# A change to a kernel

A Trainium2 kernel in raw Bass. Each change is traced through the code before it is run; then its result is given, and at the end why.

## The inputs

From the reference program:

~~~python
D_MODEL = 1024
BATCH = 1
SEQ = 256
DEPTH = 1
N_MOD = 6
EPS = 1e-6
GM_CHUNK = 128
GM_HEAD = 128
GM_GROUPS = D_MODEL // GM_HEAD
GM_WIDTH = GM_GROUPS * GM_HEAD
SSM_INNER = 2 * D_MODEL
SSM_HEAD_DIM = 64
SSM_HEADS = SSM_INNER // SSM_HEAD_DIM
SSM_GROUPS = 8
SSM_STATE = 128
SSM_CONV = 4
SSM_CHUNK = 128
CONV_DIM = SSM_INNER + 2 * SSM_GROUPS * SSM_STATE
D_FF = 4 * D_MODEL
IN_SIZES = (GM_WIDTH, GM_WIDTH, SSM_INNER, CONV_DIM, SSM_HEADS, D_MODEL, D_MODEL)
IN_WIDTH = sum(IN_SIZES)
DEPTH_2 = 2
N_MIXERS = 3
D_FF_2 = 2816
LN_EPS = 1e-5
DEEPNORM_ALPHA = (2 * DEPTH_2) ** 0.25
DEEPNORM_BETA = (8 * DEPTH_2) ** -0.25
A_HEADS = 8
A_HEAD_DIM = D_MODEL // A_HEADS
MOBA_BLOCK = 256
MOBA_TOPK = 3
MOBA_Q_CHUNK = 32
REL_BUCKETS = 32
REL_MAX_EXACT = REL_BUCKETS // 2
REL_MAX_DIST = 128
POOL_WINDOWS = (2, 4, 8, 16)
POOL_GROUP = D_MODEL // len(POOL_WINDOWS)
C_HEADS = 4
C_HEAD_DIM = D_MODEL // C_HEADS
C_CONV = 4
C_CHUNK = 64
_drawn_inputs = setup_inputs
def setup_inputs(seed=0):
    out = dict(first_inputs(seed))
    for name, value in second_inputs(seed + 1).items():
        if name != "x":
            out[name + "_2"] = value
    return out
def setup_inputs(seed=0):
    import zlib
    import numpy as np
    out = dict(_drawn_inputs(seed))
    spreads = {}
    factors = {'b_mod': 3.4,
     'gm_norm_w': 22.004,
     'gm_bs': 4.761,
     'conv_b': 8.0,
     'd_skip': 6.682,
     'ssm_norm_w': 6.571,
     'rel_bias_2': 4.799}
    for name, (base, spread) in spreads.items():
        noise = np.random.default_rng([zlib.crc32(name.encode()), seed]).standard_normal(out[name].shape)
        drawn = base * np.exp(spread * noise) if base else spread * noise
        out[name] = jnp.asarray(drawn.astype(out[name].dtype))
    for name, factor in factors.items():
        out[name] = (out[name] * factor).astype(out[name].dtype)
    return out
~~~

## The kernel

This version passes the check below. Parts that the changes do not touch are left out, as marked.

~~~python
import concourse.bass as bass
from concourse import mybir
from contextlib import ExitStack
F32 = mybir.dt.float32
F32R = mybir.dt.float32r
ACT = mybir.ActivationFunctionType
ALU = mybir.AluOpType
AX = mybir.AxisListType
P = 128
T = 256
TT = T // P
D = 1024
# ... lines 13 to 27 left out
SSM_GROUPS = 8
# ... lines 29 to 115 left out
PAIRS = 2 * SSM_GROUPS
# ... lines 117 to 131 left out
def two_blocks(nc, panels, x_in, c_in, cols_in, heads_in, ws_in, bs_in, wdt_in, rel_in, onehot_in, inv_in,
               skew, cum_rows, out):
    ctx = ExitStack()
    with ctx:
# ... lines 136 to 141 left out
        XS = sb("XS", [P, KD, 2, T])
# ... lines 143 to 167 left out
        v_nat = sb("v_nat", [P, KD, TT, P], F32, sgu)
# ... lines 169 to 191 left out
        dtv = sb("dtv", [P, 5, TT, 32], F32, phase)
# ... lines 193 to 213 left out
        v_tok = sb("v_tok", [P, TT, D], F32, attn)
# ... lines 215 to 229 left out
        banks = ctx.enter_context(nc.psum_tensor("banks", [P, 2 * BANKS, CHUNK], F32))
# ... lines 231 to 242 left out
        S = {n: sem(n) for n in (
# ... lines 244 to 248 left out
            "wdt_hi wdt_lo dt_raw dt_y dt_exp dt_one dt_ln dt_ea dt_a bs_clear bs_rounded bs_split y_log cum_done cum_got cum_copied cum_stored decay_gaps "
# ... lines 250 to 331 left out
        def run(eng, s, split, take_up):
            kb, n, kind = STAGES[s][1:4]
            if kb == 8:
                def body(g, u, turn):
# ... lines 336 to 339 left out
                    elif last:
# ... lines 341 to 364 left out
        def _(sp):
# ... lines 366 to 372 left out
            for q in range(RAW, len(PLAN) + RAW):
# ... lines 374 to 376 left out
                elif name == "mod":
# ... lines 378 to 396 left out
        def _(pool):
# ... lines 398 to 415 left out
            pool.wait_ge(S["bs_clear"], 1)
            pool.dma_start(bs[0:1, :], bs_in).then_inc(S["ws_loaded"], 16)
            pool.dma_start(bs[32:33, :], bs_in).then_inc(S["ws_loaded"], 16)
            pool.wait_ge(S["rev_copied"], HEADS // 2)
            pool.wait_ge(S["rev_other"], HEADS // 2)
            pool.dma_start(skew.rearrange("q (h t) -> q h t", t=BIAS_COLS), rev[:, :, :]).then_inc(S["rev_stored"], 16)
            pool.wait_ge(S["ws_loaded"], 48)
            pool.affine_select(out=ws[:, :, :], in_=ws[:, :, :], compare_op=ALU.is_ge, fill=0.0, base=0,
                               pattern=[[0, KD], [1, P]], channel_multiplier=-1).then_inc(S["ws_masked"], 1)
            pool.tensor_copy(ones_r[:, :], ones[0:33, :]).then_inc(S["bs_rounded"], 1)
            pool.tensor_copy(bs_r[:, :], bs[:, :]).then_inc(S["bs_rounded"], 1)
            pool.wait_ge(S["bs_rounded"], 2)
            pool.tensor_tensor(bs_r[32:33, :], bs[32:33, :], bs_r[32:33, :], ALU.subtract).then_inc(S["bs_split"], 1)
            pool.wait_ge(S["bs_split"], 1)
            pool.wait_ge(S["squares"], 2 * KD)
            pool.tensor_tensor(sq[:, 0:4, :], sq[:, 0:4, :], sq[:, 4:8, :], ALU.add).then_inc(S["v_folded"], 1)
            pool.wait_ge(S["v_folded"], 1)
            pool.tensor_tensor(sq[:, 0:2, :], sq[:, 0:2, :], sq[:, 2:4, :], ALU.add).then_inc(S["v_folded"], 1)
            def gating(m):
                pool.wait_ge(S["y_skip"], m + 1)
                pool.tensor_tensor(xbc[:, m, :], xbc[:, m, :], z_t[:, m, :], ALU.mult).then_inc(S["y_gated"], 1)
                pool.wait_ge(S["y_gated"], m + 1)
                if m >= 4:
                    pool.wait_ge(S["y_sums"], m // 2 - 1)
                pool.tensor_tensor(sq[:, m % 4, :], xbc[:, m, :], xbc[:, m, :], ALU.mult).then_inc(S["y_sq"], 1)
            def squares_added(g):
                at = 2 * (g % 2)
                pool.wait_ge(S["y_sq"], 2 * (g + 1))
                pool.tensor_tensor(sq[:, at, :], sq[:, at, :], sq[:, at + 1, :], ALU.add).then_inc(S["y_added"], 1)
            def y_lo(g):
                two = slice(2 * g, 2 * g + 2)
                pool.wait_ge(S["y_hi"], g + 1)
                pool.tensor_tensor(YB[:, two, 1, :], xbc[:, two, :], YB[:, two, 0, :], ALU.subtract)\
                    .then_inc(S["y_lo"], 1)
            def rows_in(n):
                pair = cum_rows[2 * n:2 * n + 2, :].rearrange("(o h) t -> o (h t)", o=1)
                pool.dma_start(rows[:, n % ROW_SLOTS, :], pair.to_broadcast([P, 6 * P])).then_inc(rows_landed[n % ROW_SLOTS], 16)
            pool.wait_ge(S["cum_copied"], 1)
            pool.dma_start(cum_rows, cum_row[:, :]).then_inc(S["cum_stored"], 16)
            pool.wait_ge(S["cum_stored"], 16)
            for n in range(ROW_SLOTS):
                rows_in(n)
            pool.wait_ge(S["mod_turned"], len(MOD_ORDER))
            pool.memset(causal, 1.0).then_inc(S["causal_clear"], 1)
            pool.wait_ge(S["causal_clear"], 1)
            diagonal = causal.rearrange("p (a i) -> p a i", i=P)[:, 0:3:2, :]
# ... lines 462 to 478 stand in the diff
            for g in range(4, SSM_GROUPS):
                y_lo(g)
            pool.wait_ge(half_used, 2 * FIRST_PANEL[INDEX["out"]])
            row = HEADS * BIAS_COLS - 1
            skewed = skew.rearrange("q n -> (q n)")[P - 1:P - 1 + P * row].rearrange("(q n) -> q n", n=row)
            for h in range(HEADS):
                pool.dma_start(near[:, h, :], skewed[:, h * BIAS_COLS:h * BIAS_COLS + T]).then_inc(S["near_loaded"], 16)
            def add_first_group(n):
                k = n - 2
                done = BANKS * SUMMED_AHEAD.index(NORMED[k])
                pool.wait_ge(taken, FIRST_GROUP[INDEX[NORMED[k]]] + 1)
                pool.wait_ge(S["squares"], KD * n + BANKS)
                pool.wait_ge(S["stat_sums"], n)
                total = part[:, :, :]
                for b in range(1, 5):
                    if b > 1:
                        pool.wait_ge(S["norm_part"], done + b - 1)
                    if b >= BANKS:
                        pool.wait_ge(S["squares"], KD * n + b + 1)
                    pool.tensor_tensor(total, XS[:, 0, :, :] if b == 1 else total, XS[:, b, :, :], ALU.add)\
                        .then_inc(S["norm_part"], 1)
            pool.wait_ge(half_used, 2 * FIRST_PANEL[INDEX["ff1"]])
            pool.dma_start(inv[:, :, :], inv_in).then_inc(S["inv_loaded"], 16)
            add_first_group(3)
            for i in range(6):
                if NORMED[i + 2] in SUMMED_AHEAD:
                    add_first_group(4 + i)
                if NORMED[i + 2] == "down2":
                    pool.wait_ge(half_used, 2 * FIRST_PANEL[INDEX["pool_in"]])
                    pool.memset(pu[:, :, 0:PAD], 0.0).then_inc(S["pads_clear"], 1)
                    pool.memset(pw[:, :, 0:PAD], 0.0).then_inc(S["pads_clear"], 1)
                if i < 5:
                    pool.wait_ge(S["norm_lo"], KD * (4 + i))
                for m in range(KD if i < 5 else 0):
                    at = COLS["ln_b"] + KD * i + m
                    pool.tensor_scalar(xb[:, m, :], xb[:, m, :], cols[:, at:at + 1], None, ALU.add)\
                        .then_inc(S["norm_x"], 1)
        @block.tensor
        def _(pe):
            def products(group_u, q, panel_slot, operand, k, starts, stops, chunks=range(4), ready=None, rounded=None, each=None,
                         blocks=range(BANKS)):
                def product(b, c):
                    acc = banks[:, BANKS * group_u + b, 0:T]
                    at = c * CHUNK + b * P
                    kk = k + c - chunks[0]
# ... lines 524 to 543 left out
                if each is not None:
                    pe.wait_ge(panel_lo, 2 * q + 1)
                    for b in blocks:
                        for c in range(4):
# ... lines 548 to 552 left out
                            elif c == 3:
# ... lines 554 to 726 left out
            def dt_projection():
                pe.wait_ge(S["wdt_lo"], 1)
                for t in range(TT):
# ... lines 730 to 742 left out
            def v_turned(j):
# ... lines 744 to 746 left out
                for m in (2 * j, 2 * j + 1):
                    for t in range(TT):
                        last = pe.transpose(banks[:, 5 + j % 3, (m % 2 * TT + t) * P:(m % 2 * TT + t + 1) * P],
# ... lines 750 to 752 left out
            def v_mixed(j):
# ... lines 754 to 757 left out
                whole = banks[:, MIX_BANK[j], :].rearrange("p (m t i) -> p m t i", m=2, t=TT)
                biases = bs_r[:, 2 * j * P:(2 * j + 2) * P].rearrange("q (m i) -> q m i", m=2)
                pe.matmul(whole, ones_r[:, :], biases.unsqueeze(2).to_broadcast([33, 2, TT, P]), start=True, stop=False)
                for m in (2 * j, 2 * j + 1):
                    for t in range(TT):
# ... lines 763 to 765 left out
            def running_sums():
                a_v = dtv[:, 3, :, :]
                pe.wait_ge(S["dt_a"], 1)
                pe.wait_ge(S["sgu_y"], 4)
                pe.matmul(banks[:, 5, 0:32], tri[:, :], a_v[:, 0, :], start=True, stop=True)
                pe.matmul(banks[:, 5, 32:64], ones[:, :], a_v[:, 0, :], start=True, stop=False)
                pe.matmul(banks[:, 5, 32:64], tri[:, :], a_v[:, 1, :], start=False, stop=True)
                pe.matmul(banks[0:32, 6, 0:P], a_v[:, 0, :], tri[:, :], start=True, stop=True)
                second = banks[0:32, 6, P:3 * P].rearrange("q (a i) -> q a i", a=2)
                pe.matmul(second, a_v[:, 0, :], ones[:, :].unsqueeze(1).to_broadcast([P, 2, P]), start=True, stop=False)
                pe.matmul(second, a_v[:, 1, :], tri[:, :].unsqueeze(1).to_broadcast([P, 2, P]),
# ... lines 777 to 817 left out
                    running_sums()
            B = xbc[:, 16:24, :]
            C = xbc[:, 24:32, :]
            def scores_and_tokens(g):
                if g:
                    pe.wait_ge(S["cb_copied"], g)
                pe.matmul(banks[:, 6, 0:T], B[:, g, 0:P], C[:, g, :], start=True, stop=True)
                pe.matmul(banks[:, 6, T:3 * P], B[:, g, P:T], C[:, g, P:T], start=True, stop=True)\
                    .then_inc(S["cb_done"], 1)
                if g:
                    pe.wait_ge(S["xdt_done"], 2 * g)
                for t in range(TT):
                    for m in range(2):
                        last = pe.transpose(banks[:, 4, (2 * t + m) * P:(2 * t + m + 1) * P],
                                            xbc[:, 2 * g + m, t * P:t * P + P], ident[:, :])
                last.then_inc(S["xt_done"], 1)
            def head_outputs(n):
                g = n // 2
                pe.wait_ge(S["m_done"], n + 1)
                pe.wait_ge(S["xdt_done"], 2 * (g + 1))
                if n >= 2:
                    pe.wait_ge(S["y_skip"], n - 1)
                m_of = decay(n)
                for r in range(2):
                    to = banks[HP * r:HP * r + HP, output_bank(n), 0:T]
                    cut = slice((n % 2 * 2 + r) * HP, (n % 2 * 2 + r + 1) * HP)
                    pe.matmul(to, xdt(g, 0)[:, cut], m_of[:, r * 3 * P:r * 3 * P + T], start=True, stop=False)
                    last = pe.matmul(to[:, P:T], xdt(g, 1)[:, cut], m_of[:, r * 3 * P + T:(r + 1) * 3 * P],
                                     start=False, stop=True)
                last.then_inc(S["y_done"], 1)
            def group_sums(g):
                pe.wait_ge(S["y_added"], g + 1)
                if g:
                    pe.wait_ge(S["y_var"], g)
                pe.matmul(banks[:, 3, 0:T], gmean_w[:, :], sq[:, 2 * (g % 2), :], start=True, stop=True)\
                    .then_inc(S["y_sums"], 1)
            pe.wait_ge(S["cum_copied"], 1)
            pe.wait_ge(S["cum_got"], 1)
            pe.wait_ge(S["mod_taken"], 12)
            pe.wait_ge(S["silu_done"], SSM_GROUPS - 1)
            for n in range(PAIRS):
                if n == 8:
                    pe.wait_ge(S["silu_done"], SSM_GROUPS)
                if n % 2 == 0:
                    scores_and_tokens(n // 2)
                for q, half in fill_halves(n):
# ... lines 864 to 871 stand in the diff
                if n == 1:
                    pe.wait_ge(S["y_skip"], PAIRS - 1)
# ... lines 874 to 881 stand in the diff
            stats(2, False, "out")
            busy_border("out")
            stage_k8("ff1", H, norm_block(1), hi_block(1))
            stage_long("ff2", HH, 32, operand_of("ff1", 4))
            stats(3, False, "ff2")
            busy_border("ff2")
            norm = [4]
            def feed_forward(i):
                stage_k8(f"gu{i}", H, norm_block(norm[0] - 2), hi_block(norm[0] - 2))
                stage_long(f"down{i}", HH, 22, operand_of(f"gu{i}", 2))
                stats(norm[0], True, f"down{i}")
                if i < 3:
                    busy_border(f"down{i}")
                norm[0] += 1
            feed_forward(0)
            stage_k8("qk", H, norm_block(norm[0] - 2), hi_block(norm[0] - 2))
            def value_half(g, p, half):
                q = FIRST_PANEL[INDEX["vals"]] + 2 * g + p
                pe.wait_ge(panel_lo, 2 * q + half + 1)
                if p == 0 and half == 0:
                    pe.wait_ge(taken, FIRST_GROUP[INDEX["att_out"]] - 1 + g)
                for t in range(TT):
                    to, tokens = banks[:, value_bank(g, t), :], slice(t * P, t * P + P)
                    for c in (2 * half, 2 * half + 1):
                        k, w = 4 * p + c, slice(c * CHUNK, c * CHUNK + CHUNK)
                        pe.matmul(to, H[:, k, 0, tokens], w_lo[:, q % SPLIT, w], start=k == 0, stop=False)
                        pe.matmul(to, H[:, k, 1, tokens], w_hi[:, q % SPLIT, w], start=False, stop=False)
                        last = pe.matmul(to, H[:, k, 0, tokens], w_hi[:, q % SPLIT, w], start=False, stop=k == KD - 1)
                last.then_inc(half_used, 1)
            def out_half(g, p, half):
                q = FIRST_PANEL[INDEX["att_out"]] + 2 * p + g
                pe.wait_ge(panel_lo, 2 * q + half + 1)
                for b in range(BANKS):
                    acc = banks[:, FAR + b, 0:T] if g else banks[:, NEAR + b // 2, b % 2 * T:b % 2 * T + T]
                    for c in (2 * half, 2 * half + 1):
                        k, at = 4 * p + c, c * CHUNK + b * P
                        if b == 0:
                            pe.wait_ge(S["o_lo"], k + 1)
                        pe.matmul(acc, w_lo[:, q % SPLIT, at:at + P], AO[:, k, 0, :],
                                  start=k == 0 and (g == 1 or b % 2 == 0), stop=False)
                        pe.matmul(acc, w_hi[:, q % SPLIT, at:at + P], AO[:, k, 1, :], start=False, stop=False)
                        last = pe.matmul(acc, w_hi[:, q % SPLIT, at:at + P], AO[:, k, 0, :], start=False,
                                         stop=k == KD - 1 and (g == 1 or b % 2 == 1))
                last.then_inc(half_used, 1)
            def att_scores(h):
                if h == 0:
# ... lines 928 to 1001 left out
        def _(act):
# ... lines 1003 to 1147 left out
            def logs_and_roots():
# ... lines 1149 to 1151 left out
                act.activation(dtv[:, 0, :, :], dtv[:, 0, :, :], ACT.Exp).then_inc(S["dt_exp"], 1)
# ... lines 1153 to 1156 left out
            def dt_log():
                act.wait_ge(S["dt_one"], 1)
                act.activation(dtv[:, 0, :, :], dtv[:, 0, :, :], ACT.Ln).then_inc(S["dt_ln"], 1)
# ... lines 1160 to 1183 left out
                    conv_silu(owed)
                    owed = None
                if ends and name == "v":
                    v_squares(g, 0)
                    v_squares(g, 1)
                if ends and name == "xbc":
                    owed = GROUP_ORDER["xbc"].index(g)
                if after == ("u", 1, 1):
                    logs_and_roots()
                if after == ("z", 0, 0):
                    dt_log()
                if after == ("z", 1, 0):
                    sgu_rounded(0)
                    sgu_rounded(1)
                if after == ("z", 1, 1):
                    sgu_rounded(2)
                    sgu_rounded(3)
            conv_silu(owed)
            def decay_gaps(n):
                act.wait_ge(rows_landed[n % ROW_SLOTS], 16 * (n // ROW_SLOTS) + 16)
                for r in range(2):
                    h = 2 * n + r
                    for t, (at, size) in enumerate(((0, T), (T, P))):
                        gaps = rows[:, n % ROW_SLOTS, 3 * P * r + at:3 * P * r + at + size]
                        act.activation(gaps, gaps, ACT.Relu, bias=dtv[:, 4, t, h:h + 1], scale=-1.0)\
                            .then_inc(S["decay_gaps"], 1)
            def decays(n):
                act.wait_ge(S["decay_gaps"], 4 * (n + 1))
                if n < 2:
                    act.wait_ge(S["silu_done"], SSM_GROUPS - 1 + n)
                if n >= 2:
                    act.wait_ge(S["y_done"], n - 1)
                act.activation(decay(n), rows[:, n % ROW_SLOTS, :], ACT.Exp, scale=-1.0).then_inc(S["exp_done"], 1)
            def y_roots(first, count):
                act.wait_ge(S["y_var"], first + count)
                at = first % 4
                if first == 0:
                    act.preload_act_table_set("natural_log_exp_and_others")
                act.activation(st[:, at:at + count, :], st[:, at:at + count, :], ACT.Ln).then_inc(S["y_log"], count)
                act.wait_ge(S["y_log"], first + count)
                act.activation(st[:, at:at + count, :], st[:, at:at + count, :], ACT.Exp, scale=-0.5)\
                    .then_inc(S["y_root"], count)
            def y_hi(g):
                act.wait_ge(S["y_f"], 2 * (g + 1))
                act.activation(YB[:, 2 * g:2 * g + 2, 0, :], xbc[:, 2 * g:2 * g + 2, :], ACT.Copy).then_inc(S["y_hi"], 1)
            act.wait_ge(S["sgu_lo"], 4)
# ... lines 1230 to 1237 stand in the diff
                    name, g, p = DENSE[q]
                    if p == 1 and half == 1 and name in ("gate_a", "gate_b"):
                        for h in range(2):
                            evict(gate_a if name == "gate_a" else gate_b, ACT.Tanh, name, g, h, 0.5)
                if n == 11:
                    y_roots(0, 4)
                if n >= 13:
                    y_hi(n - 13)
            y_hi(3)
            y_roots(4, 2)
            for q in range(AT["branch_ssm", 0, 0], len(DENSE)):
                name, g, p = DENSE[q]
                n = q - AT["branch_ssm", 0, 0]
                for half in range(2):
                    split_half(q + SPLIT, half)
                for half in range(2):
                    if p == 3:
                        view = MX[:, BANKS * g + 2 * half:BANKS * g + 2 * half + 2, 0, :]
                        act.wait_ge(S["mix_sum"], 2 * g + half + 1)
                        act.activation(view, ev8[:, BANKS * g + 2 * half:BANKS * g + 2 * half + 2, :], ACT.Copy, scale=0.5)\
                            .then_inc(operand_hi, 1)
                if n in (2, 3):
                    y_roots(4 + n, 1)
                if n in HIDDEN_BEHIND:
                    y_hi(4 + HIDDEN_BEHIND.index(n))
            stage("out", squares_post)
            border_root(2, False, "out")
            norm_rounded(1, ev8, mod[:, 24:32], "out")
            stage("ff1", relu2_post)
            stage("ff2", squares_post)
            border_root(3, False, "ff2")
            norm_rounded(2, xb, None, "ff2")
            norms = [3]
            def layer_norm(stage_name, last=False):
                border_root(norms[0] + 1, True, stage_name)
                at = COLS["ln_b"] + KD * (norms[0] - 3)
                if not last:
                    norm_rounded(norms[0], xb, cols[:, at:at + KD], stage_name)
                else:
                    for m in range(KD):
                        act.wait_ge(S["norm_y"], KD * norms[0] + m + 1)
                        act.activation(xb[:, m, :], xb[:, m, :], ACT.Identity, bias=cols[:, at + m:at + m + 1])\
                            .then_inc(S["norm_x"], 1)
                norms[0] += 1
            def feed_forward(i, last=False):
                load_table(ACT.Silu)
# ... lines 1284 to 1303 left out
            for i in range(14):
# ... lines 1305 to 1308 left out
                if i in (3, 7):
                    for t in range(TT):
# ... lines 1311 to 1372 left out
        def _(vec):
# ... lines 1374 to 1417 left out
            def glu_post(s, g, G):
                vec.wait_ge(activated, before("activated", s) + g + 1)
                vec.scalar_tensor_tensor(ev[:, G, 0:2, :], ev[:, G, 0:2, :], 0.5,
                                         banks[:, BANKS * G + 2:BANKS * G + BANKS, 0:T], ALU.mult, ALU.mult)\
                    .then_inc(taken, 1)
                lo_into(HH[:, 0:22, :, :], 2)(s, g, G)
            def relu2_post(s, g, G):
                vec.wait_ge(activated, before("activated", s) + g + 1)
                vec.tensor_tensor(ev[:, G, :, :], group_banks(G), ev[:, G, :, :], ALU.mult).then_inc(taken, 1)
                lo_into(HH[:, :, :, :])(s, g, G)
            def deep_x(m, e):
                return vec.scalar_tensor_tensor(xb[:, m, :], xb[:, m, :], ALPHA, e, ALU.mult, ALU.add)
            def gated_x(col):
                def new_x(m, e):
                    return vec.scalar_tensor_tensor(xb[:, m, :], e, mod[:, col + m:col + m + 1], xb[:, m, :],
                                                    ALU.mult, ALU.add)
# ... lines 1434 to 1480 left out
            def variance(n, mean, eps, stage=None):
# ... lines 1482 to 1489 left out
                elif stage in NORMED:
# ... lines 1491 to 1496 left out
            def apply_norm(k, dest, scale, bias, stage_name, mean=False, operand=True):
                def scaled(m):
                    if mean:
                        vec.wait_ge(S["norm_centred"], KD * (k - 3) + m + 1)
                    vec.scalar_tensor_tensor(dest[:, m, :], xb[:, m, :], scale[:, m:m + 1], st[:, 2, :], ALU.mult,
                                             ALU.mult).then_inc(S["norm_y"], 1)
# ... lines 1503 to 1528 left out
            def mod_sums(j, p):
# ... lines 1530 to 1534 left out
                for c in range(4):
                    weights, by = raw[:, q % RAW, c * CHUNK:c * CHUNK + CHUNK], c_r[:, 4 * p + c, 0:1]
                    if c == 0 and p == 0:
                        step(vec.tensor_scalar(to, weights, by, None, ALU.mult))
                    elif c < 3:
                        step(vec.scalar_tensor_tensor(to, weights, by, to, ALU.mult, ALU.add))
                    else:
                        vec.scalar_tensor_tensor(to, weights, by, to, ALU.mult, ALU.add).then_inc(S["mod_summed"], 1)
# ... lines 1543 to 1552 left out
            def x_scaled(m):
                vec.scalar_tensor_tensor(ev8[:, m, :], xb[:, m, :], mod[:, KD + m:KD + m + 1], st[:, 2, :], ALU.mult,
                                         ALU.mult).then_inc(S["norm_y"], 1)
# ... lines 1556 to 1561 left out
                    if m is not None:
                        x_scaled(m)
                    if m != blocks[0]:
                        x_rest(blocks[-1] if m is None else m - 1)
            vec.memset(tiny[:, :], 1.0).then_inc(S["tiny_set"], 1)
            vec.wait_ge(S["rel_loaded"], 32)
            vec.wait_ge(S["rel_masked"], 1)
            vec.tensor_copy(rel_r[:, 0, :], rel[:, :]).then_inc(S["rel_hi"], 1)
            vec.tensor_copy(onehot_r[:, :], onehot[:, :]).then_inc(S["rel_split"], 1)
            vec.wait_ge(S["rel_hi"], 1)
            vec.tensor_tensor(rel_r[:, 1, :], rel[:, :], rel_r[:, 0, :], ALU.subtract).then_inc(S["rel_split"], 1)
            for h in range(1, HEADS, 2):
                vec.wait_ge(S["rev_done"], h + 1)
                vec.tensor_copy(rev[:, h, :], banks[:, 2, :]).then_inc(S["rev_other"], 1)
            vec.wait_ge(S["squares"], KD)
            step(vec.tensor_tensor(sq[:, 0:4, :], sq[:, 0:4, :], sq[:, 4:8, :], ALU.add))
            vec.tensor_tensor(sq[:, 0:2, :], sq[:, 0:2, :], sq[:, 2:4, :], ALU.add).then_inc(S["x_folded"], 1)
            vec.wait_ge(S["params_loaded"], 16)
            mod_rowed(2)
            variance(0, False, EPS, "x")
            inverse_root(0)
            mod_rowed(0)
            mod_column(2)
            vec.wait_ge(S["mod_taken"], 1)
            x_scaled(0)
            x_scaled(1)
            mod_column(0)
            vec.wait_ge(S["mod_taken"], 2)
            split_half(0, 0)
            x_rest(0)
            x_rest(1)
            split_half(0, 1)
            x_normed(range(2, BANKS))
            split_half(1, 0)
            split_half(1, 1)
            vec.wait_ge(S["wdt_hi"], 1)
            vec.tensor_tensor(wdt_r[:, :, 1, :], wdt[:, :, :], wdt_r[:, :, 0, :], ALU.subtract).then_inc(S["wdt_lo"], 1)
            split_half(2, 0)
            split_half(2, 1)
            mod_rowed(3)
            mod_sums(1, 0)
            mod_sums(1, 1)
            mod_column(3)
            split_half(3, 0)
            mod_column(1)
            vec.wait_ge(S["mod_taken"], 4)
# ... lines 1608 to 1614 stand in the diff
                step(vec.tensor_copy(scratch, raw_dt[:, :, 1, :]))
                step(vec.tensor_tensor(y_v, raw_dt[:, :, 0, :], scratch, ALU.add))
                step(vec.tensor_tensor(y_v, y_v, heads[:, 0, :].unsqueeze(1).to_broadcast([P, TT, 32]), ALU.add))
                vec.scalar_tensor_tensor(scratch, y_v, -1.0, y_v, ALU.mult, ALU.min).then_inc(S["dt_y"], 1)
                vec.wait_ge(S["dt_y"], 1)
                vec.engine_nop().then_inc(S["dt_got"], 1)
            def dt_plus_one():
                vec.wait_ge(S["dt_exp"], 1)
                vec.tensor_scalar(scratch, scratch, 1.0, None, ALU.add).then_inc(S["dt_one"], 1)
            def dt_and_a():
                vec.wait_ge(S["dt_ln"], 1)
                step(vec.scalar_tensor_tensor(dt_v, y_v, 0.0, scratch, ALU.max, ALU.add))
                vec.wait_ge(S["dt_ea"], 1)
                vec.scalar_tensor_tensor(a_v, dt_v, -1.0, ea[:, :].unsqueeze(1).to_broadcast([P, TT, 32]),
# ... lines 1629 to 1635 stand in the diff
                for m in range(KD):
                    at = COLS["gm_norm"] + m
                    vec.scalar_tensor_tensor(v_t[:, m, :], v_t[:, m, :], cols[:, at:at + 1], st[:, 2, :], ALU.mult,
                                             ALU.mult).then_inc(S["sgu_vn"], 1)
            def sgu_gated(j):
                two = slice(2 * j, 2 * j + 2)
                vec.wait_ge(S["sgu_mix"], j + 1)
                mixed = banks[:, (6, 7, 5, 6)[j], :].rearrange("p (m t) -> p m t", m=2)
                vec.tensor_tensor(u_t[:, two, :], mixed, u_t[:, two, :], ALU.mult).then_inc(S["sgu_y"], 1)
            def sgu_rest(j):
                two = slice(2 * j, 2 * j + 2)
                vec.wait_ge(S["sgu_hi"], j + 1)
                vec.tensor_tensor(YA[:, two, 1, :], u_t[:, two, :], YA[:, two, 0, :], ALU.subtract).then_inc(S["sgu_lo"], 1)
            def other_taps(g, h):
                n = GROUP_ORDER["xbc"].index(g)
                bank = PLAN_BANKS["xbc", g][h]
                for tap in range(CONV - 2, -1, -1):
                    back = CONV - 1 - tap
                    if back == 1:
                        vec.wait_ge(S["conv_first"], BANKS * n + 2 * h + 2)
                    else:
                        vec.wait_ge(S["conv_tap"], 2 * (CONV - 2) * n + (CONV - 2) * h + back - 1)
                    for b in (2 * h, 2 * h + 1):
                        w = COLS["conv_w"] + CONV * (BANKS * g + b) + tap
                        last = vec.scalar_tensor_tensor(ev[:, n % 2, b, back:T], banks[:, bank, b % 2 * T:b % 2 * T + T - back],
                                                        cols[:, w:w + 1], ev[:, n % 2, b, back:T], ALU.mult, ALU.add)
                    last.then_inc(S["conv_tap"] if tap else half_taken["xbc"], 1)
            turned = 4
            for q in range(AT["u", 0, 0], FILL):
                name, g, p = DENSE[q]
                after = (name, g, p)
                place = PLAN.index(after)
                if after == ("z", 0, 0):
                    dt_plus_one()
                if after == ("z", 1, 0):
                    sgu_gated(0)
                    sgu_gated(1)
                if after == ("z", 1, 1):
                    sgu_gated(2)
                    sgu_gated(3)
                for half in range(2):
                    split_half(q + SPLIT, half)
                    if name == "xbc" and p == 1:
                        other_taps(g, half)
                    if half == 0 and turned < 12 and PLAN.index(("mod", MOD_ORDER[turned], 1)) < place:
                        mod_column(MOD_ORDER[turned])
# ... lines 1682 to 1701 left out
            def decayed_scores(n):
# ... lines 1703 to 1705 left out
                vec.tensor_tensor(two, two, cb[:, n // 2 % 2, :].unsqueeze(1).to_broadcast([P, 2, 3 * P]),
                                  ALU.mult).then_inc(S["m_done"], 1)
            def causal_scores(g):
# ... lines 1709 to 1711 left out
                vec.tensor_tensor(cb[:, g % 2, :], banks[:, 6, 0:3 * P], causal, ALU.mult).then_inc(S["cb_copied"], 1)
            def tokens_times_dt(g):
# ... lines 1714 to 1716 left out
                for t in range(TT):
                    vec.tensor_tensor(xdt(g, t).rearrange("p (h d) -> p h d", h=4),
                                      banks[:, 4, t * T:t * T + T].rearrange("p (h d) -> p h d", h=4),
                                      dtv[:, 2, t, 4 * g:4 * g + 4].unsqueeze(2).to_broadcast([P, 4, HP]),
                                      ALU.mult).then_inc(S["xdt_done"], 1)
            def skip(m):
                at = COLS["d_skip"] + m
                vec.wait_ge(S["y_done"], m + 1)
                vec.scalar_tensor_tensor(xbc[:, m, :], xbc[:, m, :], cols[:, at:at + 1], banks[:, output_bank(m), 0:T],
                                         ALU.mult, ALU.add).then_inc(S["y_skip"], 1)
            def y_variance(g):
                vec.wait_ge(S["y_sums"], g + 1)
                if g >= 4:
                    vec.wait_ge(S["y_f"], 2 * (g - 3))
                vec.tensor_scalar(st[:, g % 4, :], banks[:, 3, 0:T], EPS, None, ALU.add).then_inc(S["y_var"], 1)
            def y_normed(g):
                vec.wait_ge(S["y_root"], g + 1)
                for m in (2 * g, 2 * g + 1):
                    at = COLS["ssm_norm"] + m
                    vec.scalar_tensor_tensor(xbc[:, m, :], xbc[:, m, :], cols[:, at:at + 1], st[:, g % 4, :],
                                             ALU.mult, ALU.mult).then_inc(S["y_f"], 1)
            def half_banks(stage, g, h):
                return banks[:, PLAN_BANKS[stage, g][h], :].rearrange("p (b t) -> p b t", t=T)
            def bank_ready(stage, g, h, panels):
                if h == 0:
                    vec.wait_ge(first_bank_done, DENSE_ORDER.index((stage, g)) + 1)
                else:
                    vec.wait_ge(half_used, 2 * AT[stage, g, panels - 1] + 2)
            def gate_times(g, h):
                two = slice(BANKS * g + 2 * h, BANKS * g + 2 * h + 2)
                vec.wait_ge(half_taken["gate_a"], taken_count("gate_a", g, h))
                bank_ready("branch_gm", g, h, 2)
                vec.scalar_tensor_tensor(gate_a[:, two, :], gate_a[:, two, :], 1.0, half_banks("branch_gm", g, h),
                                         ALU.add, ALU.mult).then_inc(half_taken["branch_gm"], 1)
            def mixed(g, h):
                two = slice(BANKS * g + 2 * h, BANKS * g + 2 * h + 2)
                vec.wait_ge(half_taken["gate_b"], taken_count("gate_b", g, h))
                bank_ready("branch_ssm", g, h, 4)
                vec.scalar_tensor_tensor(ev8[:, two, :], gate_b[:, two, :], 1.0, half_banks("branch_ssm", g, h),
                                         ALU.add, ALU.mult).then_inc(half_taken["branch_ssm"], 1)
                vec.wait_ge(half_taken["branch_ssm"], 2 * g + h + 1)
                vec.tensor_tensor(ev8[:, two, :], ev8[:, two, :], gate_a[:, two, :], ALU.add).then_inc(S["mix_sum"], 1)
            def mixed_rest(g, h):
                two = slice(BANKS * g + 2 * h, BANKS * g + 2 * h + 2)
                vec.wait_ge(operand_hi, 2 * g + h + 1)
                vec.scalar_tensor_tensor(MX[:, two, 1, :], ev8[:, two, :], 0.5, MX[:, two, 0, :], ALU.mult, ALU.subtract)\
                    .then_inc(operand_lo, 1)
# ... lines 1764 to 1771 stand in the diff
                if n >= 5 and n % 2:
                    y_variance((n - 5) // 2)
                decayed_scores(n)
                for q, half in fill_halves(n):
                    split_half(q + SPLIT, half)
                    name, g, p = DENSE[q]
                    if p == 1 and half == 1 and name == "branch_gm":
                        for h in range(2):
                            gate_times(g, h)
                if n >= 12:
                    y_normed(n - 12)
            skip(PAIRS - 2)
            skip(PAIRS - 1)
            for q in range(AT["branch_ssm", 0, 0], len(DENSE)):
                name, g, p = DENSE[q]
                n = q - AT["branch_ssm", 0, 0]
                if n in (2, 3):
                    y_variance(4 + n)
                for half in range(2):
                    if p == 3:
                        mixed(g, half)
                    else:
                        split_half(q + SPLIT, half)
                if n in HIDDEN_BEHIND:
                    y_normed(4 + HIDDEN_BEHIND.index(n))
                if p == 3:
                    for half in range(2):
                        split_half(q + SPLIT, half)
                        mixed_rest(g, half)
            stage_x("out", gated_x(16))
            variance(2, False, EPS, "out")
            apply_norm(1, ev8, mod[:, 32:40], mod[:, 24:32], "out")
            stage("ff1", relu2_post)
            stage_x("ff2", gated_x(40))
            variance(3, False, EPS, "ff2")
            apply_norm(2, xb, cols[:, COLS["final"]:COLS["final"] + KD], None, "ff2")
            norms = [3]
            def layer_norm(stage_name, i, last=False):
                k = norms[0]
                at = KD * i
                variance(k + 1, True, LN_EPS, stage_name)
                apply_norm(k, xb, cols[:, COLS["ln_g"] + at:COLS["ln_g"] + at + KD],
                           cols[:, COLS["ln_b"] + at:COLS["ln_b"] + at + KD], stage_name, True, not last)
                norms[0] += 1
            def feed_forward(i, ln, last=False):
                stage(f"gu{i}", glu_post)
# ... lines 1818 to 1822 left out
            def biased_scores(h):
# ... lines 1824 to 1827 left out
                vec.scalar_tensor_tensor(pr[:, 0:P], b[:, 0:P], SCALE, near[:, h, P:T], ALU.mult, ALU.add)\
                    .then_inc(S["s_biased"], 1)
                vec.scalar_tensor_tensor(pr[:, P:3 * P], b[:, P:3 * P], SCALE, near[:, h, :], ALU.mult, ALU.add)\
# ... lines 1831 to 1835 left out
                vec.tensor_scalar(sm[:, h, 2:4], sm[:, h, 0:2], -1.0, None, ALU.mult).then_inc(S["s_max"], 1)
            def normed_probs(h):
# ... lines 1838 to 1840 left out
                vec.tensor_scalar(pr[:, 0:P], pr[:, 0:P], sm[:, h, 6:7], None, ALU.mult)
                vec.tensor_scalar(pr[:, P:3 * P], pr[:, P:3 * P], sm[:, h, 7:8], None, ALU.mult).then_inc(S["p_norm"], 1)
# ... lines 1843 to 1876 left out
            def pool_means(*pairs):
                edge = max(WINDOWS)
                vec.wait_ge(S["inv_loaded"], 16)
                for w in pairs:
                    b, sums = slice(2 * w, 2 * w + 2), pw[:, LEVEL[w]:LEVEL[w] + 2, PAD:]
                    mark(vec.tensor_tensor(pooled[:, b, 0:edge], sums[:, :, 0:edge],
                                           inv[:, w, :].unsqueeze(1).to_broadcast([P, 2, edge]), ALU.mult))
                    step(vec.scalar_tensor_tensor(pooled[:, b, edge:T], sums[:, :, edge:T], 1.0 / WINDOWS[w],
                                                  pu[:, b, PAD + edge:], ALU.mult, ALU.subtract))
# ... lines 1886 to 1892 left out
            def pool_scaled(n):
                for b in range(BANKS):
                    at = COLS["pool_scale"] + BANKS * (1 - n) + b
                    vec.wait_ge(S["pool_y_hi"], BANKS * n + b + 1)
                    vec.scalar_tensor_tensor(H[:, BANKS * n + b, 1, :], banks[:, pool_bank(n, b), 0:T], cols[:, at:at + 1],
                                             H[:, BANKS * n + b, 0, :], ALU.mult, ALU.subtract)\
# ... lines 1899 to 1999 left out
~~~

## The check

Each version is built for the chip and then run in the instruction-level simulator with its race detector on. The run must end, and the outputs must be finite and agree with the reference within bounds. A version can fail by a data race, a semaphore race, a deadlock, NaN or inf, wrong values, a read of memory that it has not written, or a refusal by the build. The simulator fills memory that was never written with NaN and refuses most reads of bytes that still belong to an earlier tile. The race detector takes semaphore waits and drains, with what follows from them, as order. Queue order serves between TensorE's matmuls and transposes, except in the row-tile case below; on another engine it does not order a compute instruction's write after an earlier compute instruction's read, whatever the distance. It also counts as data races, when nothing orders them, two engines on one PSUM bank and 32-partition quadrant, reads included; two matmuls from different row tiles of one tiling mode into one bank and quadrant; and two Pool instructions in which different Q7 cores both read or both write the same 16 partitions, the cores being counted from each operand's start partition. A wait on an engine's compute instruction covers its earlier compute instructions. Most reads of SBUF or PSUM bytes last written under another tensor's name are refused, padding included.

## Change 1, to the kernel above

~~~diff
--- before.py
+++ after.py
@@ -462,17 +462,17 @@
             pool.affine_select(out=diagonal, in_=diagonal, compare_op=ALU.is_ge, fill=0.0, base=0,
                                pattern=[[0, 2], [1, P]], channel_multiplier=-1).then_inc(S["causal_set"], 1)
             for n in range(PAIRS):
-                if n >= 2:
+                if n >= 2 and n % 2 == 0:
                     gating(n - 2)
                 if n + ROW_SLOTS < PAIRS:
                     pool.wait_ge(S["exp_done"], n + 1)
                     rows_in(n + ROW_SLOTS)
-                if n >= 4 and n % 2 == 0:
-                    squares_added((n - 4) // 2)
+                if n >= 2 and n % 2:
+                    gating(n - 2)
+                    squares_added((n - 3) // 2)
                 if n >= 13:
                     y_lo(n - 13)
             gating(PAIRS - 2)
-            squares_added(SSM_GROUPS - 2)
             gating(PAIRS - 1)
             y_lo(3)
             squares_added(SSM_GROUPS - 1)
@@ -864,8 +864,9 @@
                     plan_half(q, half, YA if DENSE[q][0] == "branch_gm" else H)
                 if n % 2 == 0 and n >= 4:
                     group_sums((n - 4) // 2)
-                if n:
+                if n % 2:
                     head_outputs(n - 1)
+                    head_outputs(n)
             for q in range(AT["branch_ssm", 0, 0], len(DENSE)):
                 p = DENSE[q][2]
                 n = q - AT["branch_ssm", 0, 0]
@@ -874,8 +875,6 @@
                 for half in range(2):
                     pe.wait_ge(S["y_lo"], 2 * p + half + 1)
                     plan_half(q, half, YB)
-                    if n == 0 and half == 0:
-                        head_outputs(PAIRS - 1)
                 if 1 <= n < 3:
                     group_sums(SSM_GROUPS - 3 + n)
             stage_k8("out", MX, lambda k: pe.wait_ge(operand_lo, -(-k // 2)))
@@ -1230,8 +1229,11 @@
             act.wait_ge(S["cum_got"], 1)
             decay_gaps(0)
             for n in range(PAIRS):
-                decays(n)
-                if n + 1 < PAIRS:
+                if n % 2 == 0:
+                    decays(n)
+                    decay_gaps(n + 1)
+                    decays(n + 1)
+                elif n + 1 < PAIRS:
                     decay_gaps(n + 1)
                 for q, half in fill_halves(n):
                     split_half(q + SPLIT, half)
@@ -1608,7 +1610,7 @@
             x_normed(range(BANKS, BANKS + 2))
             split_half(3, 1)
             x_normed(range(BANKS + 2, KD))
-            scratch, y_v, dt_v, a_v, ncum = (dtv[:, n, :, :] for n in range(5))
+            scratch, y_v, dt_v, a_v, run_sum = (dtv[:, n, :, :] for n in range(5))
             def dt_argument():
                 vec.wait_ge(S["dt_raw"], 1)
                 raw_dt = banks[:, 7, 0:P].rearrange("p (t a h) -> p t a h", t=TT, a=2)
@@ -1629,7 +1631,7 @@
                                          ALU.mult, ALU.mult).then_inc(S["dt_a"], 1)
             def running_sums():
                 vec.wait_ge(S["cum_done"], 1)
-                vec.tensor_scalar(ncum, banks[:, 5, 0:64].rearrange("p (t h) -> p t h", t=TT), 1.0, None, ALU.mult)\
+                vec.tensor_scalar(run_sum, banks[:, 5, 0:64].rearrange("p (t h) -> p t h", t=TT), 1.0, None, ALU.mult)\
                     .then_inc(S["cum_got"], 1)
             def v_normed():
                 vec.wait_ge(S["stat_root"], 2)
@@ -1764,8 +1766,9 @@
             vec.wait_ge(S["cum_got"], 1)
             vec.wait_ge(S["causal_set"], 1)
             for n in range(PAIRS):
-                if n >= 2:
+                if n >= 2 and n % 2 == 0:
                     skip(n - 2)
+                    skip(n - 1)
                 if n % 2 == 0:
                     causal_scores(n // 2)
                     tokens_times_dt(n // 2)
~~~

### Trace

1. The hunks in order.
   - Pool loop: `gating(n - 2)` stays ahead of the row load on even n and moves behind it on odd n. `squares_added` moves from even n, index (n-4)/2, to odd n, index (n-3)/2, and the trailing `squares_added(SSM_GROUPS - 2)` goes. Touches `sq`, `xbc`, `y_sq`, `y_added`.
   - TensorE loop: `head_outputs(n - 1)` and `head_outputs(n)` are both issued on odd n. Touches `output_bank`, `decay`, `xdt`, `y_done`.
   - TensorE tail: `head_outputs(PAIRS - 1)` leaves the first branch_ssm panel.
   - ScalarE: even n issues `decays(n)`, `decay_gaps(n + 1)`, `decays(n + 1)`; odd n issues only the next gaps. Touches `rows`, `decay`, `exp_done`.
   - VectorE: `ncum` becomes `run_sum` in two places.
   - VectorE loop: even n issues `skip(n - 2)` and `skip(n - 1)`. Touches `xbc`, output banks, `y_skip`.

2. Coverage of indices.
   - Pool: n=2 gates 0, n=3 gates 1, and so on to n=15 gating 13; the tail gates 14 and 15. `squares_added` runs 0 at n=3, 1 at n=5, up to 6 at n=15, then 7 in the tail. Each runs once.
   - TensorE: heads 0,1 at n=1, up to 14,15 at n=15, so removing the tail call loses nothing.
   - VectorE: skips 0,1 at n=2, up to 12,13 at n=14; 14,15 follow the loop.
   - ScalarE: gaps(0) before the loop; n=0 gives decays 0, gaps 1, decays 1; n=1 gives gaps 2; n=14 gives decays 14, gaps 15, decays 15; n=15 gives none.
   The orders within `y_done`, `y_skip`, `exp_done`, `decay_gaps` and `y_sq` all stay ascending, so each threshold still names the same producer. No semaphore count changes.

3. Does the pairing of heads, skips and decays form a cycle? First trips: ScalarE `decays(1)` waits `silu_done` 8, met by `conv_silu(owed)` issued earlier on that engine. VectorE `decayed_scores(0)` and `(1)` come in its n=0 and n=1. TensorE at n=1 waits `m_done` 1, then 2, with `xdt_done` 2, and raises `y_done` to 2. VectorE n=2 then needs `y_done` 1 and 2. ScalarE n=2 needs `y_done` 1 for `decays(2)` and 2 for `decays(3)`. All come from TensorE n=1. No cycle.
   Middle, n=8: `decays(9)` needs `y_done` 8, from heads 6,7 at TensorE n=7, which need `m_done` 8 from VectorE n=7, which rests on `decays(7)` at ScalarE n=6. Last: heads 14,15 need `m_done` 16, `decays(15)` needs `y_done` 14, from TensorE n=13. It closes.

4. Can the fill halves break this? ScalarE runs both decays before its fills of even n, and VectorE runs `decayed_scores(n)` before its fills of n. TensorE n=7 runs its fills before heads 6,7, and those panels were split SPLIT panels earlier. TensorE fills of n=8 now follow head 7, whose inputs come from VectorE n=7 ahead of its own n=7 splits and from ScalarE n=6. The definition of `fill_halves` is left out, but odd heads move up only past work that does not produce their inputs. No loop appears.

5. Row slots. Pool `rows_in(n + ROW_SLOTS)` waits `exp_done` n+1. ROW_SLOTS is not printed. Tried with 2: gaps(9) at ScalarE n=8 needs rows_in(9) at Pool n=7, which waits `exp_done` 8, that is `decays(7)` at ScalarE n=6. Before it on Pool stand `gating(4)` at n=6 and `gating(3)`, needing `y_skip` 5 from VectorE n=6, which needs `y_done` 5,6 from TensorE n=5. Gaps(10) at ScalarE n=9 needs rows_in(10) at Pool n=8, with `gating(6)` before it: `y_skip` 7 from VectorE n=8. Free. With 3 or more slots the rows come earlier still. The overwriting DMA still waits for the Exp that read the slot.

6. Decay storage: does the early `decays(n + 1)` overwrite live scores? `act.wait_ge(S["y_done"], n - 1)` inside `decays` travels with the call. For `decays(9)` it asks 8, so head 7 has finished, and head 7 itself waited for the VectorE product. The same holds for `decays(1)` with `silu_done` 8. The reuse distance of two heads is guarded exactly as before.

7. Output banks. `head_outputs(n)` waits `y_skip` n-1 for n>=2. At n=7: head 6 needs `y_skip` 5 and head 7 needs 6. VectorE n=6 has issued skips 4,5, giving 6. So the read of head 5's bank ends before head 7 writes. VectorE skip(6) waits `y_done` 7 and reads while head 7 may be writing. The printed body of `output_bank` is missing, but the wait lets skip(n-1) stay outstanding while head n is written, so neighbouring heads need different banks; the old order allowed the same overlap of head n with skip(n-1). Head 1 arrives one trip earlier, after `m_done` 2, thus (as far as decayed_scores follows the Exp) after `silu_done` 8. Matmuls split over partitions 0-63 and 64-127 are column tiles with full K, so the row-tile rule does not arise.

8. The tail bank. Head 15 used to come after half 0 of the first branch_ssm panel and now comes before it. The following `pe.wait_ge(S["y_skip"], PAIRS - 1)` still precedes panel n=1. Panel n=0 could not hold head 15's bank earlier, since head 15 was then written with `start=True` in the middle of that panel. VectorE's skip(15) needs `y_done` 16, available from TensorE n=15. Nothing there is delayed.

9. Pool squares against TensorE sums. Even n on TensorE: `group_sums((n-4)/2)` asks `y_added` (n-2)/2. At n=8: `y_added` 3, from `squares_added(2)` at Pool n=7, asking `y_sq` 6, with `gating(5)` just issued; that needs `y_skip` 6 from VectorE n=6. VectorE n=9 then runs `y_variance(2)`, needing `y_sums` 3. Good. At n=14: `y_added` 6 from Pool n=13. In the tail, `group_sums(6)` asks 7, from Pool n=15, placed before `y_lo(2)`.
   Reuse of `sq`: `gating(4)` writes slot 0 after `y_sums` 1, hence after `group_sums(0)`, which itself waited for `squares_added(0)`. `gating(7)` writes slot 3 after `y_sums` 2; `squares_added(1)`, which read slot 3, precedes that sum. `gating(14)` asks `y_sums` 6, from TensorE n=14. Swapping `squares_added(0)` ahead of `gating(2)` involves disjoint slots 0,1 and 2.

10. Late normalising chain. ScalarE `y_roots(0, 4)` at n=11 needs `y_var` 4, from VectorE n=11, needing `y_sums` 4 from TensorE n=10, needing `y_added` 4 from Pool n=9. `y_normed(0)` at VectorE n=12 follows. `y_variance(4)` at n=13 asks `y_f` 2, issued at n=12. Pool n=13 `y_lo(0)` needs `y_hi` 1 from ScalarE n=13; Pool n=14 and 15 match likewise. The final `gating(14)` needs skip(14), which needs `y_done` 15. No blocked chain.

11. Does VectorE lose an ordering for `cb` or `xdt`? The waits at the head of `causal_scores` and `tokens_times_dt` are left out, but the new second skip adds a wait on `y_done` n before them; head n-1 had waited for `decayed_scores(n-1)`. That wait covers more earlier work than the old skip did. Skip writes `xbc[:, m, :]` after `y_done`, which covers the earlier TensorE transposes of that block.

12. The rename: `run_sum` is still `dtv[:, 4, :, :]`, written in `running_sums` and read by ScalarE after `cum_got`. The printed lines hold no other use of `ncum`; some VectorE lines are left out.

13. Weighing: no fault was met. The riskiest new access is `decays(n + 1)` writing ahead of the fills, closed by its own `act.wait_ge(S["y_done"], n - 1)`, with odd heads moved up to supply it; head n's bank is closed by the `y_skip` wait. Residual doubt lies in the unprinted `output_bank` and the left-out waits. A pass is expected.

Verdict before the run: it passes the check (chance of passing: 85 in 100).

### Result

The version passed the check. It also gave the right result on a Trainium2 chip.

## Why change 1 passed

A near version failed with a data race:

~~~text
RaceCondition: Single-core race (core 0)
READ(XS) without proper synchronization with prior op WRITE(XS) which is Pool instruction #87, but this READ is only synchronized with Pool instructions through #83.
Prior Instruction I-445 :  PL TensorTensor wait:S[y_sq]>=14 out=[dt.float32@XS_set+256:[[4096, 128], [1, 256]]] in=[dt.float32@XS_set+256:[[4096, 128], [1, 256]], dt.float32@XS_set+768:[[4096, 128], [1, 256]]] op=AluOpType.add  update:S[y_added]++1
[cut]
~~~

From that version to this one:

~~~diff
--- before.py
+++ after.py
@@ -474,5 +474,4 @@
                     y_lo(n - 13)
             gating(PAIRS - 2)
-            squares_added(SSM_GROUPS - 2)
             gating(PAIRS - 1)
             y_lo(3)
~~~

The fold of the squares is in place: `squares_added(g)` writes `sq[:, at, :]` with itself plus `sq[:, at + 1, :]`, and `group_sums(g)` reads that slot once `y_added` reaches g+1. So each g must run exactly once; this rule comes from the code.

The moved loop call `squares_added((n - 3) // 2)` covers 0 to 6 over n=3 to 15, and the tail covers 7. Removing `squares_added(SSM_GROUPS - 2)` keeps this right.

The near version keeps that call, so index 6 runs at n=15 and again after `gating(PAIRS - 2)`. The message's Pool add waits `y_sq` >= 14, which is g=6. From the n=15 add, `y_lo(2)` is one instruction, `gating(14)` two, and the repeat the fourth: this matches #83 and #87.

The reader is cut off; likely it is the matmul of `group_sums(6)`, whose `y_added` wait of 7 the first add meets, leaving the repeat's write unordered. The repeat would also add slot 1 twice and raise `y_added` to 8 before `squares_added(7)`, letting `group_sums(7)` start early (not run).

The trace in hindsight. The forecast was right. Step 2 decided it, listing `squares_added` 0 to 6 in the loop and 7 in the tail, "Each runs once"; step 9 added that `group_sums(6)` asks `y_added` 7 from Pool n=15. The last step ranked `decays(n + 1)` as riskiest, while the near run shows the fold count is a place where this change could break. Steps 4, 5, 6, 7, 8, 11 and 12 lean on unprinted definitions or waits: `fill_halves`, `ROW_SLOTS` tried as 2, `decay`, `output_bank`, the heads of `causal_scores` and `tokens_times_dt`. The pass settles those doubts for the simulator, and the correct chip run agrees.

To carry over. When a loop's trailing call is moved into the loop by an index shift, list every index over loop and tail: a repeated in-place add changes the data after the first add's count has released the reader, and its own increment is taken as the next add's completion.
